# Attention phase: how the softmax reciprocals reach the PE matmul that spreads them over partitions

A Trainium2 kernel in raw Bass, reviewed for correctness before it was run.

## The reference

~~~python
import jax, jax.numpy as jnp
from jax import lax
import numpy as np
D_MODEL = 1024
BATCH = 1
SEQ = 2048
DEPTH = 1
C_CONV = 512
CONV_WIDTH = 31
N_HEADS = 8
HEAD_DIM = 64
H_IDX = 8
D_IDX = 64
TOPK_MAX = 256
Q_BLOCK = 128
D_FF = 2816
N_BRANCH = 2
RMS_EPS = 1e-6
LN_EPS = 1e-5
IN_SIZES = (2 * C_CONV, N_HEADS * HEAD_DIM, HEAD_DIM, HEAD_DIM, H_IDX * D_IDX, D_IDX, H_IDX, N_BRANCH * D_MODEL)
N_IN = 2 * C_CONV + N_HEADS * HEAD_DIM + 2 * HEAD_DIM + H_IDX * D_IDX + D_IDX + H_IDX + N_BRANCH * D_MODEL
kernel_name = "hybrid_conformer_conv_dsa_gated_block"
def _rmsnorm(x, g):
    x32 = x.astype(jnp.float32)
    y = x32 * lax.rsqrt(jnp.mean(x32 * x32, axis=-1, keepdims=True) + RMS_EPS)
    return (y * g.astype(jnp.float32)).astype(x.dtype)
def _layernorm(x, g, b):
    x32 = x.astype(jnp.float32)
    mu = jnp.mean(x32, axis=-1, keepdims=True)
    xc = x32 - mu
    y = xc * lax.rsqrt(jnp.mean(xc * xc, axis=-1, keepdims=True) + LN_EPS)
    return (y * g.astype(jnp.float32) + b.astype(jnp.float32)).astype(x.dtype)
def _alibi_slopes(n):
    return jnp.exp2(-8.0 * jnp.arange(1, n + 1, dtype=jnp.float32) / n)
def _split_cols(u):
    parts, off = [], 0
    for sz in IN_SIZES:
        parts.append(u[..., off:off + sz])
        off += sz
    return parts
def _conv_module(u, conv_w, conv_b, ln_g, ln_b, w_pw_out):
    a, gt = u[..., :C_CONV], u[..., C_CONV:]
    h = a * jax.nn.sigmoid(gt)
    h = lax.conv_general_dilated(
        h, conv_w[:, None, :].astype(h.dtype), window_strides=(1,),
        padding=[(CONV_WIDTH - 1, 0)],
        dimension_numbers=('NWC', 'WIO', 'NWC'), feature_group_count=C_CONV) + conv_b
    h = jax.nn.silu(_layernorm(h, ln_g, ln_b))
    return h @ w_pw_out
def _dsa_attention(q, k, v, q_idx, k_idx, w_idx, slopes):
    B, L = q.shape[0], q.shape[1]
    topk = min(TOPK_MAX, L // 4)
    nb = L // Q_BLOCK
    def to_blocks(a):
        return jnp.moveaxis(a.reshape((B, nb, Q_BLOCK) + a.shape[2:]), 1, 0)
    s_pos = jnp.arange(L)
    gather = jax.vmap(lambda table, ii: table[ii])
    def block(xs):
        start, qb, qib, wb = xs
        t = start + jnp.arange(Q_BLOCK)
        causal = s_pos[None, :] <= t[:, None]
        rel = jax.nn.relu(jnp.einsum('bqhd,bsd->bqhs', qib, k_idx))
        score = jnp.einsum('bqh,bqhs->bqs', wb, rel).astype(jnp.float32)
        score = jnp.where(causal[None], score, -jnp.inf)
        _, idx = lax.top_k(score, topk)
        k_sel = gather(k, idx)
        v_sel = gather(v, idx)
        att = jnp.einsum('bqhd,bqkd->bhqk', qb, k_sel).astype(jnp.float32) * (HEAD_DIM ** -0.5)
        dist = (t[None, :, None] - idx).astype(jnp.float32)
        att = att - slopes[None, :, None, None] * dist[:, None]
        valid = (idx <= t[None, :, None])[:, None]
        att = jnp.where(valid, att, -jnp.inf)
        p = jax.nn.softmax(att, axis=-1).astype(v.dtype)
        return jnp.einsum('bhqk,bqkd->bqhd', p, v_sel)
    starts = jnp.arange(nb, dtype=jnp.int32) * Q_BLOCK
    out = lax.map(block, (starts, to_blocks(q), to_blocks(q_idx), to_blocks(w_idx)))
    return jnp.moveaxis(out, 0, 1).reshape(B, L, N_HEADS * HEAD_DIM)
def setup_inputs(seed: int = 0) -> dict:
    key = jax.random.key(seed)
    ks = jax.random.split(key, 20)
    f32 = jnp.float32
    def nrm(k, shape, fan_in):
        return jax.random.normal(k, shape, f32) * (fan_in ** -0.5)
    def gain(k, shape):
        return 1.0 + 0.02 * jax.random.normal(k, shape, f32)
    return {
        "x": jax.random.normal(ks[0], (BATCH, SEQ, D_MODEL), f32),
        "norm_mix": gain(ks[1], (DEPTH, D_MODEL)),
        "w_in": nrm(ks[2], (DEPTH, D_MODEL, N_IN), D_MODEL),
        "b_gate": 0.02 * jax.random.normal(ks[3], (DEPTH, N_BRANCH * D_MODEL), f32),
        "conv_w": nrm(ks[4], (DEPTH, CONV_WIDTH, C_CONV), CONV_WIDTH),
        "conv_b": 0.02 * jax.random.normal(ks[5], (DEPTH, C_CONV), f32),
        "conv_ln_g": gain(ks[6], (DEPTH, C_CONV)),
        "conv_ln_b": 0.02 * jax.random.normal(ks[7], (DEPTH, C_CONV), f32),
        "w_conv_out": nrm(ks[8], (DEPTH, C_CONV, D_MODEL), C_CONV),
        "w_attn_out": nrm(ks[9], (DEPTH, N_HEADS * HEAD_DIM, D_MODEL), N_HEADS * HEAD_DIM),
        "w_out": nrm(ks[10], (DEPTH, D_MODEL, D_MODEL), D_MODEL),
        "norm_ffn": gain(ks[11], (DEPTH, D_MODEL)),
        "w_ffn_gate": nrm(ks[12], (DEPTH, D_MODEL, D_FF), D_MODEL),
        "w_ffn_up": nrm(ks[13], (DEPTH, D_MODEL, D_FF), D_MODEL),
        "w_ffn_down": nrm(ks[14], (DEPTH, D_FF, D_MODEL), D_FF),
        "norm_final": gain(ks[15], (D_MODEL,)),
    }
def reference(x, norm_mix, w_in, b_gate, conv_w, conv_b, conv_ln_g, conv_ln_b,
              w_conv_out, w_attn_out, w_out, norm_ffn, w_ffn_gate, w_ffn_up,
              w_ffn_down, norm_final):
    B, L, _ = x.shape
    slopes = _alibi_slopes(N_HEADS)
    for layer in range(DEPTH):
        h = _rmsnorm(x, norm_mix[layer])
        u = h @ w_in[layer]
        u_conv, u_q, u_k, u_v, u_qi, u_ki, u_wi, u_g = _split_cols(u)
        y_conv = _conv_module(u_conv, conv_w[layer], conv_b[layer], conv_ln_g[layer],
                              conv_ln_b[layer], w_conv_out[layer])
        q = u_q.reshape(B, L, N_HEADS, HEAD_DIM)
        q_idx = u_qi.reshape(B, L, H_IDX, D_IDX) * (D_IDX ** -0.5)
        w_idx = u_wi * (H_IDX ** -0.5)
        y_attn = _dsa_attention(q, u_k, u_v, q_idx, u_ki, w_idx, slopes) @ w_attn_out[layer]
        g = jax.nn.sigmoid(u_g + b_gate[layer])
        merged = g[..., :D_MODEL] * y_conv + g[..., D_MODEL:] * y_attn
        x = x + merged @ w_out[layer]
        hf = _rmsnorm(x, norm_ffn[layer])
        x = x + (jax.nn.silu(hf @ w_ffn_gate[layer]) * (hf @ w_ffn_up[layer])) @ w_ffn_down[layer]
    return _rmsnorm(x, norm_final)
_drawn_inputs = setup_inputs
def setup_inputs(seed=0):
    import zlib
    import numpy as np
    out = dict(_drawn_inputs(seed))
    spreads = {}
    factors = {'b_gate': 8.0,
     'conv_b': 4.221,
     'conv_ln_g': 6.853,
     'conv_ln_b': 8.0,
     'norm_ffn': 4.074,
     'norm_final': 2.862}
    for name, (base, spread) in spreads.items():
        noise = np.random.default_rng([zlib.crc32(name.encode()), seed]).standard_normal(out[name].shape)
        drawn = base * np.exp(spread * noise) if base else spread * noise
        out[name] = __import__('jax').numpy.asarray(drawn.astype(out[name].dtype))
    for name, factor in factors.items():
        out[name] = (out[name] * factor).astype(out[name].dtype)
    return out
~~~

## The kernel before

This version passed the check below.

Parts that the change does not touch are left out, as marked.

~~~python
import concourse.bass as bass
from concourse import mybir
from concourse.bass import ds
from contextlib import ExitStack
def build_block(nc, A):
    f32, f32r = mybir.dt.float32, mybir.dt.float32r
    i32 = mybir.dt.int32
    ALU, ACT, AX = mybir.AluOpType, mybir.ActivationFunctionType, mybir.AxisListType
    P = 128
    SEQ, D = A["x"].shape[1], A["x"].shape[2]
    CC = A["conv_b"].shape[1]
    TAPS = A["conv_w"].shape[1]
    DFF = A["w_ffn_gate"].shape[2]
    HEADS, DH, TOPK = 8, 64, 256
    RMS_EPS, LN_EPS = 1e-6, 1e-5
    ROWS = 512
    GROUPS = SEQ // ROWS
    RT = ROWS // P
    KD = D // P
    KC = CC // P
    NF = DFF // P
    PARTS = [8, 8, 6]
    assert sum(PARTS) == NF
    LN_MEAN, LN_VAR = (5, 4, 4, 4), (6, 5, 5, 5)
    MASKED = -3.0e37
    BIG = 1.0e30
    COL_A, COL_GT = 0, CC
    COL_Q = 2 * CC
    COL_KV = COL_Q + HEADS * DH
    COL_QI = COL_KV + 2 * DH
    COL_KIWI = COL_QI + HEADS * DH
    COL_GA = COL_KIWI + DH + HEADS
    COL_GB = COL_GA + D
    N_CONV, N_Q, N_GATE, N_CO = 2 * KC, 2 * HEADS * DH // P, KD, KC
    A_CONV, A_Q = 0, N_CONV
    A_KV = A_Q + N_Q
    A_KIWI = A_KV + 1
    A_GB = A_KIWI + 1
    A_GA = A_GB + N_GATE
    A_CO = A_GA + N_GATE
    KEYS_FIRST = [A_KIWI, *range(A_Q + 4, A_Q + 8), *range(N_CONV), *range(A_Q, A_Q + 4), *range(A_KV, A_KV + 1),
                  *range(A_GB, A_CO + N_CO)]
    LEN = {"A": A_CO + N_CO, "C": HEADS * DH // P + KD, "F": 3 * NF}
    ORDER = [("A", 0), ("C", 0)]
# ... lines 45 to 47 left out
    BASE, TOTAL = {}, 0
# ... lines 49 to 52 left out
    PLACE = {"A": 0, "C": LEN["A"], "F": LEN["A"] + LEN["C"]}
    KEPT = sum(LEN.values())
    PHASE_OF = [ph for ph in ORDER for _ in range(LEN[ph[0]])]
    FRESH = [g == 0 for _, g in PHASE_OF]
    NTH_FRESH = [sum(FRESH[:c]) for c in range(TOTAL)]
    SLOT = [(c - BASE[PHASE_OF[c]]) % (2 if FRESH[c] else 3) for c in range(TOTAL)]
    LANDING = [sum(not FRESH[b] and SLOT[b] == SLOT[c] for b in range(c)) for c in range(TOTAL)]
# ... lines 60 to 98 left out
    IDX_UNITS = [sum(HEADS * len(units(b)) for b in blocks(g) if picks(b)) for g in range(GROUPS)]
    BITS = 31
    SPLIT = RT // 2
    COUNT_DVE, COUNT_ACT = SEQ - TOPK, SEQ
    PICKED = [sum(picks(b) for b in blocks(g)) for g in range(GROUPS)]
# ... lines 104 to 110 left out
    wu_v = A["w_ffn_up"][0].rearrange("(k p) n -> p k n", p=P)
    wd_v = A["w_ffn_down"][0].rearrange("(k p) n -> p k n", p=P)
    gb_dram = nc.dram_tensor("gate_b_scratch", (GROUPS, P, KD, ROWS), f32, kind="Internal").ap()
    ma_dram = nc.dram_tensor("conv_branch_scratch", (GROUPS, P, KD, ROWS), f32, kind="Internal").ap()
    x1_dram = nc.dram_tensor("x1_scratch", (GROUPS, P, RT, D), f32, kind="Internal").ap()
    kept_dram = nc.dram_tensor("split_weights_scratch", (KEPT, P, 2, 1024), f32, kind="Internal").ap()
    qs_dram = nc.dram_tensor("q_scratch", (GROUPS, P, HEADS, ROWS), f32, kind="Internal").ap()
    ctx = ExitStack()
    with ctx:
        def sb(name, shape, dt):
            return ctx.enter_context(nc.sbuf_tensor(name, shape, dt))
        def region(first, second):
            with nc.sbuf_tensor(*first) as a:
                pass
            return a, sb(*second)
        def sem(name):
            return ctx.enter_context(nc.semaphore(name))
        attn, HT = region(("attn", [P, 2 * KD * ROWS], f32), ("HT", [P, 2, KD, ROWS], f32r))
        GAIN = attn[:, 6 * ROWS:8 * ROWS]
        NY = attn[:, KD * ROWS:2 * KD * ROWS].rearrange("p (t d) -> p t d", t=RT)
        att = attn[:, 0:4 * ROWS].rearrange("p (j n) -> p j n", j=4)
        bcs = attn[:, 4 * ROWS + 2 * P:4 * ROWS + 4 * P].rearrange("p (s n) -> p s n", s=2)
        pvl = attn[0:DH, 5 * ROWS:6 * ROWS].rearrange("p (s n) -> p s n", s=2)
        probs, HF = region(("probs", [P, 4 * SEQ], f32), ("HF", [P, 2, KD, ROWS], f32r))
        XR, QS = region(("XR", [P, RT, D], f32), ("QS", [P, HEADS, ROWS], f32r))
        YS, QI = region(("YS", [P, RT, D], f32), ("QI", [P, HEADS, ROWS], f32r))
        DIAG = YS[:, 0, 0:2 * P].rearrange("p (t n) -> p t n", t=2)
        M = QI[:, :, :].rearrange("p (m a) n -> p m (a n)", m=2)
        ATS = QI[:, :, :].rearrange("p (m a) n -> p m a n", m=2)
        KH = sb("KH", [P, SEQ], f32r)
        KL = sb("KL", [P, SEQ], f32r)
        IH = sb("IH", [P, SEQ], f32r)
        IL = sb("IL", [P, SEQ], f32r)
        VV = sb("VV", [P, SEQ // P, 2, DH], f32r)
        WS = sb("WS", [P, 2, 2, 1024], f32r)
        RAW, W3 = region(("RAW", [P, 2, 1024], f32), ("W3", [P, 2, 1024], f32r))
        TMP, PT = region(("TMP", [P, 4, 512], f32), ("PT", [P, 2, 2, 512], f32r))
        W_SIZE = KC * (ROWS + TAPS - 1) + KC * ROWS + KD * ROWS
        W, WR = region(("W", [P, W_SIZE], f32), ("WR", [P, W_SIZE], f32r))
        XA = W[:, 0:RT * D].rearrange("p (t d) -> p t d", t=RT)
        VECTORS = (RT + 2) * D
        GW = ROWS + TAPS - 1
        GLU = W[:, 0:KC * GW].rearrange("p (c n) -> p c n", c=KC)
        ACC = W[:, KC * GW:KC * GW + KC * ROWS].rearrange("p (c n) -> p c n", c=KC)
        SWISH = [WR[:, at:at + KC * ROWS].rearrange("p (c n) -> p c n", c=KC) for at in (0, KC * GW)]
        SGA = W[:, KC * GW + KC * ROWS:].rearrange("p (c n) -> p c n", c=KD)
        XF = W[:, KC * GW + KC * ROWS:].rearrange("p (t d) -> p t d", t=RT)
        SC = W[:, 0:RT * SEQ].rearrange("p (t n) -> p t n", t=RT)
        SC0 = probs[:, 0:RT * 2 * ROWS].rearrange("p (t n) -> p t n", t=RT)[:, :, ROWS:2 * ROWS]
        GB = W[:, 0:KD * ROWS].rearrange("p (c n) -> p c n", c=KD)
        MA = W[:, KD * ROWS:2 * KD * ROWS].rearrange("p (c n) -> p c n", c=KD)
        HIST = sb("HIST", [P, KC, TAPS - 1], f32)
        ident = sb("ident", [P, P], f32)
        meanm = sb("meanm", [P, P], f32)
        upper = sb("upper", [P, P], f32)
# ... lines 166 to 181 left out
        den = sb("den", [P, 4, 2], f32)
        rs = sb("rs", [P, 2, 2], f32)
        PS = ctx.enter_context(nc.psum_tensor("PS", [P, 8, 512], f32))
        TAPSUM = PS[:, 4:8, :]
        V_MIX, V_FFN, V_BG, V_CB, V_LG, V_LB = 0, 8, 16, 32, 36, 40
# ... lines 187 to 189 left out
        w_hi, w_lo, w_used = sem("w_hi"), sem("w_lo"), sem("w_used")
        consts_in, consts_pool, vec_psum, vec_ready = sem("consts_in"), sem("consts_pool"), sem("vec_psum"), sem("vec_ready")
        dstep, gstep = sem("dve_step"), sem("pool_step")
        x_rows = [sem(f"x_row{t}") for t in range(RT)]
        x_in, ssq_done, rstd_done, sqrt_done = sem("x_in"), sem("ssq_done"), sem("rstd_done"), sem("sqrt_done")
        eps_ready, root_done, diag_ready = sem("eps_ready"), sem("root_done"), sem("scaled_identity_ready")
        factors_ready, third_scaled, fourth_scaled = sem("factors_ready"), sem("third_row_scaled"), sem("fourth_row_scaled")
        xn_ready, xt_psum, t_hi, t_ready = sem("xn_ready"), sem("xt_psum"), sem("t_hi"), sem("t_ready")
        sig_done, glu_done, conv_step = sem("sig_done"), sem("glu_done"), sem("conv_step")
        q_hi, q_free = sem("q_hi"), sem("q_free")
        kv_copied, kv_psum, v_hi, v_ready = sem("kv_copied"), sem("kv_psum"), sem("v_hi"), sem("v_ready")
        acc_ready, mean_psum, sq_done, var_psum, ln_sqrt, ln_ready = (sem("acc_ready"), sem("mean_psum"), sem("sq_done"),
                                                                      sem("var_psum"), sem("ln_sqrt"), sem("ln_ready"))
        xc_ready, sw_done, sw_hi, sw_ready = sem("xc_ready"), sem("sw_done"), sem("sw_hi"), sem("sw_ready")
        gate_free, gb_stage, gb_out, ma_done, ma_out = sem("gate_free"), sem("gb_stage"), [sem("gb_out0"), sem("gb_out1")], sem("ma_done"), [sem("ma_out0"), sem("ma_out1")]
        qs_out, qs_first, qs_in = sem("qs_out"), sem("qs_first_rows_in"), [sem(f"qs_in{t}") for t in range(RT)]
        idx_psum, idx_relu, idx_sum, wi_psum, wi_copied = sem("idx_psum"), sem("idx_relu"), sem("idx_sum"), sem("wi_psum"), sem("wi_copied")
        bit_step, topk_done, dist_ready = sem("bit_step"), sem("topk_done"), sem("dist_ready")
        trial_ready, act_counted = sem("trial_ready"), sem("rows_counted_by_act")
        mark_step, marked0, marked, m0_ready, m_ready, s_psum, s_masked, exp_done = sem("mark_step"), sem("first_keys_marked"), sem("keys_marked"), sem("first_mask_ready"), sem("mask_ready"), sem("s_psum"), sem("scores_masked"), sem("exp_done")
        pt_psum, pt_hi, pt_ready, pt_used = sem("pt_psum"), sem("pt_hi"), sem("pt_ready"), sem("pt_used")
        recip_done, pv_psum, bc_done, att_done = sem("recip_done"), sem("pv_psum"), sem("bc_copied"), sem("att_done")
        att_summed = sem("att_summed")
        at_hi, at_ready = sem("at_hi"), sem("at_ready")
        gm_in, mg_sum, mg_hi, mg_ready = sem("gates_in"), sem("merged_sum"), sem("merged_hi"), sem("merged_ready")
        xr_in, wo_psum, x1_done, x1_out = sem("xr_in"), sem("wo_psum"), sem("x1_done"), sem("x1_out")
        x1_in, sg_done, up_done, h_prod, h_hi, h_ready = sem("x1_in"), sem("silu_done"), sem("up_copied"), sem("h_product"), sem("h_hi"), sem("h_ready")
        y_psum, y_copied, y_added, ny_done = sem("y_psum"), sem("y_copied"), sem("y_added"), sem("ny_done")
        gain_in, f_ssq, f_rstd, last_gained, f_gained, y_out = sem("gain_in"), sem("f_ssq"), sem("f_rstd"), sem("last_gained"), sem("f_gained"), sem("y_out")
        def norm_a(g):
            return max(0, 2 * g - 1)
        def norm_f(g):
            return min(2 * g + 2, 2 * GROUPS - 1)
        def ways(g):
            return (4, 2) if g < 2 else (2, 1)
        def prob(g, i, e):
            held = ways(g)[0]
            n = 2 * SEQ // held
            at = (i % held * 2 + e) * n
            return probs[:, at:at + n]
        def half_tiles(n):
            return min(n, 2 * ((n + 3) // 4))
        def slots(g):
# ... lines 233 to 240 left out
        PAIRS = RT * HEADS // 2
# ... lines 242 to 248 left out
        PT_BASE = [sum(len(slots(a)[0]) for a in range(g)) for g in range(GROUPS)]
        def parts_of(g):
            return (g + 2) // 2
        PART_BASE = [sum(2 * PAIRS * parts_of(a) for a in range(g)) for g in range(GROUPS)]
# ... lines 253 to 262 left out
        EXP_BASE = [sum((4 if halved(a) else 2) * PAIRS for a in range(g)) for g in range(GROUPS)]
# ... lines 264 to 276 left out
        MASK_BASE = [sum((RT - 1) * (a + 1) for a in range(g)) for g in range(GROUPS + 1)]
# ... lines 278 to 281 left out
        def _(sp):
# ... lines 283 to 340 left out
            for ph, g in ORDER:
# ... lines 342 to 370 left out
                else:
                    f0 = 0
                    for n in PARTS:
# ... lines 374 to 377 left out
                        if f0 + n == NF:
                            sp.wait_ge(w_used, c0 - 2 * n)
                            sp.dma_start(GAIN, A["norm_final"].rearrange("(a n) -> a n", a=1).to_broadcast([P, D])).then_inc(gain_in, 16)
                        for j in range(n):
                            load(c0 + j, (c0 + j) % 2, cols((c0 + j) % 2, 1), wd_v[:, f0 + j:f0 + j + 1, :])
# ... lines 383 to 394 left out
        def _(pool):
# ... lines 396 to 406 left out
            def lo_run(c0, n):
                for j in range(n):
                    lo(c0 + j, j % 2)
            chained(nc.gpsimd.memset(ident[:, :], 0.0))
            chained(nc.gpsimd.affine_select(out=ident[:, :], in_=ident[:, :], compare_op=ALU.not_equal, fill=1.0, base=0,
                                            pattern=[[-1, P]], channel_multiplier=1))
            nc.gpsimd.memset(meanm[:, :], 1.0 / CC)
# ... lines 414 to 416 left out
            def distances(g):
                if g > 0:
                    pool.wait_ge(topk_done, g + 1)
                nc.gpsimd.iota(dist[:, :], pattern=[[1, 512]], base=0, channel_multiplier=-1,
                               allow_small_or_imprecise_dtypes=True).then_inc(dist_ready, 1)
            def finish_row(g, t, gain):
                if gain:
# ... lines 424 to 428 left out
            def weigh(g, i):
# ... lines 430 to 432 left out
                pool.wait_ge(att_summed, n + 1)
                nc.gpsimd.tensor_tensor(out=out, in0=out, in1=bcs[:, n % 2, :], op=ALU.mult).then_inc(att_done, 2)
            def masks(g, t):
                for s, w in units(RT * g + t):
# ... lines 437 to 526 left out
        def _(act):
# ... lines 528 to 578 left out
            for ph, g in ORDER:
                c0 = BASE[ph, g]
                if ph == "A":
# ... lines 582 to 625 left out
                    def index_relus():
                        nonlocal idx_done
                        start = idx_done
                        for b in blocks(g):
                            if not picks(b):
                                continue
                            for h in range(HEADS):
                                for s, w in units(b):
# ... lines 634 to 637 left out
                                    nc.scalar.activation(TMP[:, idx_done % 4, 0:w], PS[:, idx_bank(g, n), 0:w],
                                                         ACT.Relu, scale=DH ** -0.5).then_inc(idx_relu, 1)
                                    idx_done += 1
                                    if g == 1 and 3 * KD - 1 in woven_steps(g, n - 1):
# ... lines 642 to 682 left out
                    nc.scalar.activation(VV[:, RT * g:RT * g + RT, 0, :],
                                         PS[:, 2, :].rearrange("p (t d) -> p t d", t=RT)[:, :, DH:2 * DH], ACT.Copy).then_inc(v_hi, 1)
                    for d in range(KD):
                        c = c0 + A_GA + d
# ... lines 687 to 721 left out
                elif ph == "C":
                    table, at = slots(g)
                    held, lag = ways(g)
                    U = g + 1
                    def bc_copy(k):
# ... lines 727 to 729 left out
                        n = PAIRS * g + i
                        act.wait_ge(pv_psum, n + 1)
                        if n >= 2:
                            act.wait_ge(att_done, 2 * (n - 1))
                        nc.scalar.activation(pvl[:, n % 2, :], PS[DH:P, 6 + n % 2, 0:2 * P], ACT.Copy)
                        nc.scalar.activation(bcs[:, n % 2, :], PS[:, 6 + n % 2, 2 * P:3 * P], ACT.Copy).then_inc(bc_done, 1)
                    def exponential(i, e, k0, k1):
                        row = prob(g, i, e)[:, k0 * P:k1 * P]
# ... lines 738 to 745 left out
                    for i in range(PAIRS + lag):
                        for e in range(2):
# ... lines 748 to 760 left out
                            if i < PAIRS:
                                tiles = RT * g + i // (HEADS // 2) + 1
                                act.wait_ge(s_masked, part(g, i, e, parts_of(g) - 1) + 1)
                                if e == 0 and i >= held:
                                    act.wait_ge(recip_done, PAIRS * g + i - held + 1)
                                exponential(i, e, 0, half_tiles(tiles) if halved(g) else tiles)
                    for k in range(len(table) - 3, len(table) - 1):
                        bc_copy(k)
                    for j in range(HEADS // 2):
                        if j == HEADS // 2 - 1:
                            bc_copy(len(table) - 1)
                        act.wait_ge(att_done, 2 * (PAIRS * (g + 1) - HEADS // 2 + j + 1))
                        nc.scalar.activation(ATS[:, 0, j, :], att_j(j), ACT.Copy).then_inc(at_hi, 1)
                    act.dma_start(XR[:, :, :], x_v[:, RT * g:RT * g + RT, :]).then_inc(xr_in, 16)
# ... lines 775 to 880 left out
        def _(dve):
# ... lines 882 to 910 left out
            def scaled_pairs(n, src, dst):
                first = 0 if n == 0 else 1
                chained(factors(n, 0))
                for r in range(2):
                    nc.vector.tensor_scalar(DIAG[:, r, :], ident[:, :], ssq[:, 2, r:r + 1], None, ALU.mult).then_inc(diag_ready, 1)
                factors(n, 1).then_inc(factors_ready, 1)
                dve.wait_ge(factors_ready, first + 1)
# ... lines 918 to 924 left out
            MARKS = 4
# ... lines 926 to 995 left out
            for ph, g in ORDER:
                c0 = BASE[ph, g]
                if ph == "A":
# ... lines 999 to 1070 left out
                    def search_begin():
# ... lines 1072 to 1077 left out
                        chained(nc.vector.tensor_scalar(flip[:, :], count[:, :], float(TOPK), -1.0, ALU.is_lt, ALU.mult))
                        ins = nc.vector.tensor_tensor(out=cand[:, :], in0=trial[:, 0:1].to_broadcast([P, RT]), in1=flip[:, :], op=ALU.bitwise_xor)
                        if split_counts(g):
                            ins.then_inc(trial_ready, 1)
# ... lines 1082 to 1084 left out
                    TURNS = 3 if split_counts(g) else len(chosen) + 2
                    def one_bit(i):
# ... lines 1087 to 1091 left out
                        turn(nc.vector.scalar_tensor_tensor(out=change[:, :], in0=count[:, :], scalar=float(TOPK),
                                                            in1=trial[:, ds(i, 1)].to_broadcast([P, RT]),
                                                            op0=ALU.is_lt, op1=ALU.mult))
                        turn(nc.vector.scalar_tensor_tensor(out=cand[:, :], in0=change[:, :],
                                                            scalar=trial[:, ds(i + 1, 1)],
                                                            in1=cand[:, :], op0=ALU.bitwise_xor, op1=ALU.bitwise_xor))
                    def one_bit_split(i):
# ... lines 1099 to 1106 left out
                        turn(nc.vector.scalar_tensor_tensor(out=change[:, :], in0=count[:, :], scalar=float(COUNT_DVE - TOPK),
                                                            in1=trial[:, ds(i, 1)].to_broadcast([P, RT]),
                                                            op0=ALU.is_gt, op1=ALU.mult))
                        nc.vector.scalar_tensor_tensor(out=cand[:, :], in0=change[:, :], scalar=trial[:, ds(i + 1, 1)],
# ... lines 1111 to 1145 left out
                    if g == 0:
# ... lines 1147 to 1149 left out
                        dve.wait_ge(wi_psum, 1)
                        nc.vector.tensor_copy(wi[:, :, :], PS[:, 1, :].rearrange("p (t d) -> p t d", t=RT)[:, :, DH:DH + HEADS]).then_inc(wi_copied, 1)
                        dve.wait_ge(wi_copied, 1)
                        index_rows()
# ... lines 1154 to 1184 left out
                    if g > 0:
                        nc.vector.tensor_copy(wi[:, :, :], PS[:, 3, :].rearrange("p (t d) -> p t d", t=RT)[:, :, DH:DH + HEADS])
                    nc.vector.tensor_tensor(out=VV[:, RT * g:RT * g + RT, 1, :],
                                            in0=PS[:, 2, :].rearrange("p (t d) -> p t d", t=RT)[:, :, DH:2 * DH],
                                            in1=VV[:, RT * g:RT * g + RT, 0, :].bitcast(f32), op=ALU.subtract).then_inc(v_ready, 1)
                    taps(TAPS - 8, TAPS - 1)
# ... lines 1191 to 1239 left out
                elif ph == "C":
                    table, at = slots(g)
                    held, lag = ways(g)
                    U = g + 1
                    def weigh(k):
# ... lines 1245 to 1248 left out
                        t, j = i // (HEADS // 2), i % (HEADS // 2)
                        dve.wait_ge(bc_done, n + 1)
                        for e in range(2):
                            ins = nc.vector.tensor_tensor(out=att[DH * e:DH * e + DH, j, t * P:(t + 1) * P],
                                                          in0=PS[0:DH, 6 + n % 2, e * P:(e + 1) * P],
                                                          in1=pvl[:, n % 2, e * P:(e + 1) * P], op=ALU.add)
                        ins.then_inc(att_summed, 1)
                    for i in range(PAIRS + lag):
# ... lines 1257 to 1259 left out
                        for e in range(2):
# ... lines 1261 to 1283 left out
                                for k in ks:
                                    w = table[k][2] * 2 * P
                                    dve.wait_ge(pt_hi, PT_BASE[g] + k + 1)
                                    nc.vector.tensor_tensor(out=pt_hl(g, k, len(table), 1, w), in0=PS[:, 4 + k % 2, 0:w],
                                                            in1=pt_hl(g, k, len(table), 0, w).bitcast(f32), op=ALU.subtract).then_inc(pt_ready, 1)
                                    if marking and step < MARKS:
                                        mark(t, RT * g + t, u_mark, step)
                                        step += 1
                                    weigh(k - 3)
                            if i >= lag:
                                if e == 0:
                                    n = PAIRS * g + i - lag
                                    dve.wait_ge(exp_done, exps_to(g, i - lag, 4))
                                    if n >= 2:
                                        dve.wait_ge(pv_psum, n - 1)
                                    total = den[:, (i - lag) % held, :]
                                    if halved(g):
                                        chained(nc.vector.tensor_tensor(out=rs[:, n % 2, :], in0=total, in1=den[:, (i - lag) % held + held, :],
                                                                        op=ALU.add))
                                        total = rs[:, n % 2, :]
                                    nc.vector.reciprocal(rs[:, n % 2, :], total).then_inc(recip_done, 1)
                        while marking and step < MARKS:
                            mark(t, RT * g + t, u_mark, step)
                            step += 1
                    for k in range(len(table) - 3, len(table) - 1):
                        weigh(k)
                    for j in range(HEADS // 2):
                        if j == HEADS // 2 - 1:
                            weigh(len(table) - 1)
                        dve.wait_ge(at_hi, HEADS // 2 * g + j + 1)
                        nc.vector.tensor_tensor(out=ATS[:, 1, j, :], in0=att_j(j), in1=ATS[:, 0, j, :].bitcast(f32),
                                                op=ALU.subtract).then_inc(at_ready, 1)
                    dve.wait_ge(gm_in, 32 * (g + 1))
                    if g > 0:
                        dve.wait_ge(y_out, 16 * RT * g)
                    for d in range(KD):
                        dve.wait_ge(w_used, c0 + d // 2 + 1)
                        chained(nc.vector.tensor_tensor(out=GB[:, d, :], in0=PS[:, d % 4, :], in1=GB[:, d, :], op=ALU.mult))
                        nc.vector.tensor_tensor(out=GB[:, d, :], in0=GB[:, d, :], in1=MA[:, d, :], op=ALU.add).then_inc(mg_sum, 1)
                        if d >= 1:
                            dve.wait_ge(mg_hi, KD * g + d)
                            nc.vector.tensor_tensor(out=HT[:, 1, d - 1, :], in0=GB[:, d - 1, :], in1=HT[:, 0, d - 1, :].bitcast(f32),
                                                    op=ALU.subtract).then_inc(mg_ready, 1)
# ... lines 1327 to 1360 left out
        def _(pe):
            mm = nc.tensor.matmul
            def transposed(n, src, k, bank):
                pe.wait_ge(xn_ready, RT * n)
                for t in range(RT):
                    ins = nc.tensor.transpose(PS[:, bank, t * P:(t + 1) * P], src[:, t, k * P:(k + 1) * P], ident[:, :])
                ins.then_inc(xt_psum, 1)
            def transposed_pairs(n, src, dst):
                first = 0 if n == 0 else 1
                for k in [*range(2, KD), 0, 1]:
                    if n == 0 and k == 0:
                        pe.wait_ge(vec_ready, 2)
                    for t in range(2):
                        pe.wait_ge(diag_ready, 2 * first + t + 1)
                        mm(PS[:, k, t * P:(t + 1) * P], src[:, t, k * P:(k + 1) * P], DIAG[:, t, :], start=True, stop=True)
                pe.wait_ge(third_scaled, first + 1)
                pe.wait_ge(fourth_scaled, first + 1)
                for k in range(KD):
                    for t in range(2, RT):
                        ins = nc.tensor.transpose(PS[:, k, t * P:(t + 1) * P], dst[:, t, k * P:(k + 1) * P], ident[:, :])
                    ins.then_inc(xt_psum, 1)
            def arrived(c):
# ... lines 1383 to 1386 left out
            def col_chunk(c, bank, src, ready=None, ready_at=0):
                arrived(c)
                for k in range(KD):
                    if ready is not None:
                        pe.wait_ge(ready, ready_at + k + 1)
                    wh, wl = (split(c, part)[:, k * P:(k + 1) * P] for part in range(2))
                    mm(PS[:, bank, :], wh, src[:, 0, k, :], start=k == 0, stop=False)
                    mm(PS[:, bank, :], wh, src[:, 1, k, :], start=False, stop=False)
                    ins = mm(PS[:, bank, :], wl, src[:, 0, k, :], start=False, stop=k == KD - 1)
                ins.then_inc(w_used, 1)
            def chunk_step(c, bank, src, i):
                if i == 0:
                    arrived(c)
                k, part = i // 3, i % 3
                ins = mm(PS[:, bank, :], split(c, part // 2)[:, k * P:(k + 1) * P], src[:, part % 2, k, :], start=i == 0, stop=i == 3 * KD - 1)
                if i == 3 * KD - 1:
                    ins.then_inc(w_used, 1)
            def half_chunk(c, banks, src, ready=None, ready_at=0):
                arrived(c)
                for e in range(2):
                    for k in range(KC):
# ... lines 1408 to 1410 left out
                        o = PS[:, banks[e], :]
                        mm(o, split(c, 0)[:, at], src(0, k), start=k == 0, stop=False)
                        mm(o, split(c, 0)[:, at], src(1, k), start=False, stop=False)
                        ins = mm(o, split(c, 1)[:, at], src(0, k), start=False, stop=k == KC - 1)
                ins.then_inc(w_used, 1)
            def row_chunk(c, src, k, first, last, order, row_done=None, held_by=None):
                arrived(c)
                for t in order:
                    if held_by is not None and t in held_by:
                        pe.wait_ge(*held_by[t])
                    for part in range(2):
                        lhs = src[:, part, k, t * P:(t + 1) * P]
                        for w_part in range(2 - part):
                            for half in range(2):
                                ins = mm(PS[:, 2 * t + half, :], lhs, split(c, w_part)[:, half * 512:(half + 1) * 512],
                                         start=first and part == 0 and w_part == 0, stop=last and part == 1)
                    if row_done is not None and t != order[-1]:
# ... lines 1428 to 1430 left out
            pe.wait_ge(consts_in, 16 * 7)
            nc.tensor.transpose(PS[:, 0, 0:44], vrow[:, :], ident[0:44, 0:44])
            for c in range(KC):
                ins = nc.tensor.transpose(PS[:, 1, 32 * c:32 * c + TAPS], cwrow[:, c * P:(c + 1) * P], ident[0:TAPS, 0:TAPS])
            ins.then_inc(vec_psum, 1)
            idx_done, h_done = 0, 0
            for ph, g in ORDER:
                c0 = BASE[ph, g]
                if ph == "A":
# ... lines 1440 to 1446 left out
                    def index_scores():
                        nonlocal idx_done
                        start = idx_done
                        for t, b in enumerate(blocks(g)):
                            if not picks(b):
                                continue
                            for h in range(HEADS):
                                for s, w in units(b):
# ... lines 1455 to 1464 left out
                                    o, lhs = PS[:, idx_bank(g, n), 0:w], QI[:, h, t * P:(t + 1) * P]
                                    mm(o, lhs, IH[:, s:s + w], start=True, stop=False)
                                    mm(o, lhs, IL[:, s:s + w], start=False, stop=True).then_inc(idx_psum, 1)
                                    idx_done += 1
                                    if g > 0:
# ... lines 1470 to 1479 left out
                    if g == 0:
# ... lines 1481 to 1487 left out
                        for t in range(RT):
                            ins = nc.tensor.transpose(PS[:, 1, t * P:(t + 1) * P], TMP[:, 3, t * P:(t + 1) * P], ident[:, :])
                        ins.then_inc(wi_psum, 1)
                        index_scores()
# ... lines 1492 to 1528 left out
                    for j in range(1 if g == 0 else 2):
                        for t in range(RT):
                            ins = nc.tensor.transpose(PS[:, 2 + j, t * P:(t + 1) * P], TMP[:, 2 + j, t * P:(t + 1) * P], ident[:, :])
                    ins.then_inc(kv_psum, 1)
                    for d in range(KD):
# ... lines 1534 to 1537 left out
                        if d == LN_MEAN[g]:
                            pe.wait_ge(acc_ready, g + 1)
                            for c in range(KC):
                                ins = mm(PS[:, 2, :], meanm[:, :], ACC[:, c, :], start=c == 0, stop=c == KC - 1)
                            ins.then_inc(mean_psum, 1)
                        elif d == LN_VAR[g]:
                            for c in range(KC):
                                pe.wait_ge(sq_done, KC * g + c + 1)
                                ins = mm(PS[:, 3, :], meanm[:, :], TMP[:, c, :], start=c == 0, stop=c == KC - 1)
                            ins.then_inc(var_psum, 1)
                        col_chunk(c0 + A_GA + d, d % 2, HT)
# ... lines 1549 to 1560 left out
                elif ph == "C":
# ... lines 1562 to 1565 left out
                    U = g + 1
                    def transposes(k):
# ... lines 1568 to 1573 left out
                        for a in range(tiles):
                            for e in range(2):
                                ins = nc.tensor.transpose(PS[:, 4 + k % 2, (2 * a + e) * P:(2 * a + e + 1) * P],
                                                          prob(g, i, e)[:, (k0 + a) * P:(k0 + a + 1) * P], ident[:, :])
                        ins.then_inc(pt_psum, 1)
                    def values(k):
                        if k < 0:
                            return
                        i, k0, tiles = table[k]
                        n = PAIRS * g + i
                        if k0 == 0 and n >= 2:
                            pe.wait_ge(att_summed, n - 1)
                        pe.wait_ge(pt_ready, PT_BASE[g] + k + 1)
                        o = PS[:, 6 + n % 2, 0:2 * P]
                        end = RT * g + i // (HEADS // 2)
                        for a in range(tiles):
                            v = VV[:, k0 + a, :, :].rearrange("p s d -> p (s d)")
                            p_hi, p_lo = (pt_hl(g, k, len(table), part, 4 * P)[:, a * 2 * P:(a + 1) * 2 * P] for part in range(2))
                            mm(o, v, p_hi, start=k0 + a == 0, stop=False)
                            ins = mm(o, v, p_lo, start=False, stop=k0 + a == end)
                        ins.then_inc(pt_used, 1)
                        if k0 + tiles == end + 1:
                            pe.wait_ge(recip_done, n + 1)
                            if n >= 2:
                                pe.wait_ge(bc_done, n - 1)
                            for e in range(2):
                                ins = mm(PS[DH * e:DH * e + DH, 6 + n % 2, 2 * P:3 * P], rs[:, n % 2, e:e + 1].to_broadcast([P, DH]),
                                         ident[:, :], start=True, stop=True)
                            ins.then_inc(pv_psum, 1)
                    for i in range(PAIRS + lag):
                        for e in range(2):
                            if i < PAIRS:
                                t, h = i // (HEADS // 2), 2 * (i % (HEADS // 2)) + e
                                if g > 0 and t == 0 and e == 0:
                                    pe.wait_ge(qs_in[h // 2] if h else qs_first, 16 * g)
                                elif g > 0 and t == 1 and h == 0:
                                    pe.wait_ge(qs_in[0], 16 * g)
                                lhs = QS[:, h, t * P:(t + 1) * P]
                            for v, ks in woven(g, i, e, lag, at):
                                if v is not None:
                                    r = part(g, i, e, v)
                                    s0, w0 = part_span(RT * g + t, v)
                                    if r >= PART_BASE[g] + 2:
                                        pe.wait_ge(s_masked, r - 1)
                                    elif g > 0:
                                        pe.wait_ge(ny_done, RT * (g - 1) + r - PART_BASE[g] + 1)
                                    for at_s in range(0, w0, 512):
                                        s, w = s0 + at_s, min(512, w0 - at_s)
                                        o = score_bank(r)[:, at_s:at_s + w]
                                        mm(o, lhs, KH[:, s:s + w], start=True, stop=False)
                                        ins = mm(o, lhs, KL[:, s:s + w], start=False, stop=True)
                                    ins.then_inc(s_psum, 1)
                                for k in ks:
# ... lines 1627 to 1670 left out
_INS = ["x", "norm_mix", "w_in", "b_gate", "conv_w", "conv_b", "conv_ln_g", "conv_ln_b", "w_conv_out", "w_attn_out",
        "w_out", "norm_ffn", "w_ffn_gate", "w_ffn_up", "w_ffn_down", "norm_final"]
def kernel(**inputs):
# ... lines 1674 to 1678 left out
    for name in _INS:
        a = np.ascontiguousarray(inputs[name])
        arrays[f"in_{name}"] = a
        aps[name] = nc.dram_tensor(f"in_{name}", a.shape, mybir.dt.from_np(a.dtype), kind="ExternalInput").ap()
    aps["out"] = nc.dram_tensor("out_0", arrays["in_x"].shape, mybir.dt.float32, kind="ExternalOutput").ap()
# ... lines 1684 to 1687 left out
~~~

## The change

The reciprocals of the softmax sums are broadcast across partitions by a matmul against the identity. Here VectorE first spreads each pair's two reciprocals into a dense [128, 128] tile `rsb`, double-buffered in a free strip of the attention region. One full-width matmul per pair then replaces two 64-column matmuls that took a zero-step broadcast of `rs` as the stationary operand. A new semaphore `rsb_ready` hands the tile from VectorE to PE.

~~~diff
--- before.py
+++ after.py
@@ -128,8 +128,9 @@
         attn, HT = region(("attn", [P, 2 * KD * ROWS], f32), ("HT", [P, 2, KD, ROWS], f32r))
         GAIN = attn[:, 6 * ROWS:8 * ROWS]
         NY = attn[:, KD * ROWS:2 * KD * ROWS].rearrange("p (t d) -> p t d", t=RT)
         att = attn[:, 0:4 * ROWS].rearrange("p (j n) -> p j n", j=4)
+        rsb = attn[:, 4 * ROWS:4 * ROWS + 2 * P].rearrange("p (s n) -> p s n", s=2)
         bcs = attn[:, 4 * ROWS + 2 * P:4 * ROWS + 4 * P].rearrange("p (s n) -> p s n", s=2)
         pvl = attn[0:DH, 5 * ROWS:6 * ROWS].rearrange("p (s n) -> p s n", s=2)
         probs, HF = region(("probs", [P, 4 * SEQ], f32), ("HF", [P, 2, KD, ROWS], f32r))
         XR, QS = region(("XR", [P, RT, D], f32), ("QS", [P, HEADS, ROWS], f32r))
@@ -207,9 +208,9 @@
         bit_step, topk_done, dist_ready = sem("bit_step"), sem("topk_done"), sem("dist_ready")
         trial_ready, act_counted = sem("trial_ready"), sem("rows_counted_by_act")
         mark_step, marked0, marked, m0_ready, m_ready, s_psum, s_masked, exp_done = sem("mark_step"), sem("first_keys_marked"), sem("keys_marked"), sem("first_mask_ready"), sem("mask_ready"), sem("s_psum"), sem("scores_masked"), sem("exp_done")
         pt_psum, pt_hi, pt_ready, pt_used = sem("pt_psum"), sem("pt_hi"), sem("pt_ready"), sem("pt_used")
-        recip_done, pv_psum, bc_done, att_done = sem("recip_done"), sem("pv_psum"), sem("bc_copied"), sem("att_done")
+        rsb_ready, recip_done, pv_psum, bc_done, att_done = sem("rsb_ready"), sem("recip_done"), sem("pv_psum"), sem("bc_copied"), sem("att_done")
         att_summed = sem("att_summed")
         at_hi, at_ready = sem("at_hi"), sem("at_ready")
         gm_in, mg_sum, mg_hi, mg_ready = sem("gates_in"), sem("merged_sum"), sem("merged_hi"), sem("merged_ready")
         xr_in, wo_psum, x1_done, x1_out = sem("xr_in"), sem("wo_psum"), sem("x1_done"), sem("x1_out")
@@ -1301,8 +1302,11 @@
                                         chained(nc.vector.tensor_tensor(out=rs[:, n % 2, :], in0=total, in1=den[:, (i - lag) % held + held, :],
                                                                         op=ALU.add))
                                         total = rs[:, n % 2, :]
                                     nc.vector.reciprocal(rs[:, n % 2, :], total).then_inc(recip_done, 1)
+                                    dve.wait_ge(recip_done, n + 1)
+                                    nc.vector.tensor_copy(rsb[:, n % 2, :].rearrange("p (f d) -> p f d", f=2),
+                                                          rs[:, n % 2, :].rearrange("p (f o) -> p f o", o=1).to_broadcast([P, 2, DH])).then_inc(rsb_ready, 1)
                         while marking and step < MARKS:
                             mark(t, RT * g + t, u_mark, step)
                             step += 1
                     for k in range(len(table) - 3, len(table) - 1):
@@ -1592,15 +1596,12 @@
                             mm(o, v, p_hi, start=k0 + a == 0, stop=False)
                             ins = mm(o, v, p_lo, start=False, stop=k0 + a == end)
                         ins.then_inc(pt_used, 1)
                         if k0 + tiles == end + 1:
-                            pe.wait_ge(recip_done, n + 1)
+                            pe.wait_ge(rsb_ready, n + 1)
                             if n >= 2:
                                 pe.wait_ge(bc_done, n - 1)
-                            for e in range(2):
-                                ins = mm(PS[DH * e:DH * e + DH, 6 + n % 2, 2 * P:3 * P], rs[:, n % 2, e:e + 1].to_broadcast([P, DH]),
-                                         ident[:, :], start=True, stop=True)
-                            ins.then_inc(pv_psum, 1)
+                            mm(PS[:, 6 + n % 2, 2 * P:3 * P], rsb[:, n % 2, :], ident[:, :], start=True, stop=True).then_inc(pv_psum, 1)
                     for i in range(PAIRS + lag):
                         for e in range(2):
                             if i < PAIRS:
                                 t, h = i // (HEADS // 2), 2 * (i % (HEADS // 2)) + e
~~~

## The check

The check is the build for the chip, then a run in the instruction-level simulator with its race detector on. The run must end, and the outputs must be finite and agree with the reference within bounds. The ways it can end:

A. it passes
B. a data race: two accesses to the same memory (SBUF, PSUM or DRAM) that nothing orders, a PSUM bank conflict among them
C. a semaphore race: a wait that different increments can meet, or an increment or clear that is not ordered with a wait and can change what the wait sees
D. deadlock or hang: instructions wait on each other for ever, whether the build finds the cycle, the simulator stops, or the run times out
E. NaN or inf turns up in an output or on the way
F. wrong values: finite, but they differ from the reference by more than the check allows
G. a read of memory that was never written or still holds another tile's data, or an access out of bounds
H. the build refuses the kernel: no space, an operand or instruction that the hardware rules do not allow, or a check of the builder such as low-precision accumulation
I. the chip stops the program with an error

## The review, before the run

**Layout and values.** The copy gives `rsb[p, n%2, f*64+d] = rs[p, n%2, f]`. With `ident` moving, `out[m, j] = sum_p rsb[p, m]*ident[p, j] = rs[j, m//64]`. The two old matmuls wrote the same thing: rows 0-63 from e=0 and rows 64-127 from e=1. Both operands are plain f32, as before, so there is no rounding change. The output is 128 fp32 columns within one bank. The shapes agree: the output view is [P, 2, 64] and the input is [P, 2, 1] broadcast to [P, 2, DH].

**Address overlap.** In columns of `attn`:
- `att` is 0-2048.
- `rsb` is 2048-2304.
- `bcs` is 2304-2560.
- `pvl` is 2560-3072.
- `GAIN` is 3072-4096.
- `NY` is 4096-8192.

The strip was a gap between `att` and `bcs`. It aliases only `HT[:, 0, 4, 0:256]`.

**HT before the first rsb write of a group.** PE reads HT in phase A. VectorE reaches the copy after `dve.wait_ge(exp_done, exps_to(g, i - lag, 4))`. ACT's exponentials wait on `s_masked`, which follows `s_psum` from PE score matmuls issued after phase A in PE program order. In group 0 VectorE computed HT's low half from its high half, so it is also ordered after ACT's earlier write there.

**HT after the last rsb read.** The merged high half overwrites `HT[:, 0, 4, :]`. It follows `mg_sum`, which VectorE raises only after `dve.wait_ge(w_used, c0 + d // 2 + 1)`. PE uses those weights after all its value matmuls. ACT has also waited on `pv_psum` for every pair in its broadcast copies.

**RAW on rs.** The reciprocal increments `recip_done`. The copy sits behind `dve.wait_ge(recip_done, n + 1)` with `n = PAIRS*g + i - lag` and one increment per pair, so the count is exact. This wait is needed, because same-engine order does not make a read after write safe. In the halved case the sum into `rs` is chained, so it is complete before the in-place reciprocal.

**RAW on rsb.** One `rsb_ready` increment per pair meets `pe.wait_ge(rsb_ready, n + 1)`. Only VectorE increments it, in order. The total is 64 for 4 groups of 16 pairs.

**WAR on rsb and rs.** Slot n%2 was last used by pair n-2. VectorE waits `pv_psum >= n-1` before its reciprocal work on pair n. That increment sits on the matmul that read pair n-2's `rsb`, and that matmul itself waited for the copy out of `rs`. For n=2 the wait is `pv_psum >= 1`, which is pair 0 done.

**PSUM banks 6 and 7.** The value group is closed by `stop=k0 + a == end` before the reciprocal matmul. Its `start=True` clears written bits on all four quadrants, exactly as the two old matmuls did together, and leaves the data. The Trainium skill's PSUM page states that first_mm clears bits rather than bytes. Bank reuse is still guarded by `pe.wait_ge(bc_done, n - 1)` and `att_summed`. ACT reads after `pv_psum`, and VectorE reads after `bc_done`, so the two do not meet in a bank.

**Other recip_done users.** ACT still waits on it before reusing a `den`/`probs` slot. The increment stays on the reciprocal, which is the reader of `den`, except in the halved case, where the chained sum before it reads `den`. PE's new wait is strictly later than the old one, so no ordering is lost.

**Deadlock.** The new edge runs from the reciprocal to the copy to PE. Between the two VectorE instructions there is only a wait on VectorE's own earlier increment, so no cycle is added.

**Build.** One more semaphore makes a little over 110 in the visible list, against the 256 on the core, of which some are reserved. The copy has one SBUF input, so there is no quadrant mismatch. The stationary operand is now dense, 128 by 128.

**Least trusted place.** This is the alias of `rsb` with `HT[:, 0, 4, :]`, because the phase A users of HT are partly out of view. The neighbouring `bcs` and `att` already rely on the same hand-over from HT and back. The 3-D `to_broadcast` is the second doubt; it only gives a trailing size-1 dimension step zero.

Chances: A 91%, B 4%, C 1%, D 1%, E 0.5%, F 1%, G 0.5%, H 1%, I 0%.

Forecast: A

## The result

The version passed the check. It also gave the right result on a Trainium2 chip.

## An earlier try

An earlier version of this change was refused by the build:

~~~text
AssertionError: matmul: the stationary operand (lhsT) lowers to [[4, 128], [1, 2], [0, 64]], which must be a [K, M] pattern with exactly one free dimension (got 3 dims including the partition dim); slice or rearrange lhsT so its free dims merge (the compiler back end: "RHS AP can only have one free dimension")
  line 1682, in kernel: build_block(nc, aps)
  line 1360, in build_block: @block.tensor
  line 1626, in _: values(k - 2)
  line 1600, in values: mm(PS[:, 6 + n % 2, 2 * P:3 * P], both, ident[:, :], start=True, stop=True).then_inc(pv_psum, 1)
~~~

From that version to this one:

~~~diff
--- before.py
+++ after.py
@@ -123,18 +123,19 @@
             with nc.sbuf_tensor(*first) as a:
                 pass
             return a, sb(*second)
         def sem(name):
             return ctx.enter_context(nc.semaphore(name))
         attn, HT = region(("attn", [P, 2 * KD * ROWS], f32), ("HT", [P, 2, KD, ROWS], f32r))
         GAIN = attn[:, 6 * ROWS:8 * ROWS]
         NY = attn[:, KD * ROWS:2 * KD * ROWS].rearrange("p (t d) -> p t d", t=RT)
         att = attn[:, 0:4 * ROWS].rearrange("p (j n) -> p j n", j=4)
+        rsb = attn[:, 4 * ROWS:4 * ROWS + 2 * P].rearrange("p (s n) -> p s n", s=2)
         bcs = attn[:, 4 * ROWS + 2 * P:4 * ROWS + 4 * P].rearrange("p (s n) -> p s n", s=2)
         pvl = attn[0:DH, 5 * ROWS:6 * ROWS].rearrange("p (s n) -> p s n", s=2)
         probs, HF = region(("probs", [P, 4 * SEQ], f32), ("HF", [P, 2, KD, ROWS], f32r))
         XR, QS = region(("XR", [P, RT, D], f32), ("QS", [P, HEADS, ROWS], f32r))
         YS, QI = region(("YS", [P, RT, D], f32), ("QI", [P, HEADS, ROWS], f32r))
         DIAG = YS[:, 0, 0:2 * P].rearrange("p (t n) -> p t n", t=2)
         M = QI[:, :, :].rearrange("p (m a) n -> p m (a n)", m=2)
         ATS = QI[:, :, :].rearrange("p (m a) n -> p m a n", m=2)
         KH = sb("KH", [P, SEQ], f32r)
@@ -202,19 +203,19 @@
                                                                       sem("var_psum"), sem("ln_sqrt"), sem("ln_ready"))
         xc_ready, sw_done, sw_hi, sw_ready = sem("xc_ready"), sem("sw_done"), sem("sw_hi"), sem("sw_ready")
         gate_free, gb_stage, gb_out, ma_done, ma_out = sem("gate_free"), sem("gb_stage"), [sem("gb_out0"), sem("gb_out1")], sem("ma_done"), [sem("ma_out0"), sem("ma_out1")]
         qs_out, qs_first, qs_in = sem("qs_out"), sem("qs_first_rows_in"), [sem(f"qs_in{t}") for t in range(RT)]
         idx_psum, idx_relu, idx_sum, wi_psum, wi_copied = sem("idx_psum"), sem("idx_relu"), sem("idx_sum"), sem("wi_psum"), sem("wi_copied")
         bit_step, topk_done, dist_ready = sem("bit_step"), sem("topk_done"), sem("dist_ready")
         trial_ready, act_counted = sem("trial_ready"), sem("rows_counted_by_act")
         mark_step, marked0, marked, m0_ready, m_ready, s_psum, s_masked, exp_done = sem("mark_step"), sem("first_keys_marked"), sem("keys_marked"), sem("first_mask_ready"), sem("mask_ready"), sem("s_psum"), sem("scores_masked"), sem("exp_done")
         pt_psum, pt_hi, pt_ready, pt_used = sem("pt_psum"), sem("pt_hi"), sem("pt_ready"), sem("pt_used")
-        recip_done, pv_psum, bc_done, att_done = sem("recip_done"), sem("pv_psum"), sem("bc_copied"), sem("att_done")
+        rsb_ready, recip_done, pv_psum, bc_done, att_done = sem("rsb_ready"), sem("recip_done"), sem("pv_psum"), sem("bc_copied"), sem("att_done")
         att_summed = sem("att_summed")
         at_hi, at_ready = sem("at_hi"), sem("at_ready")
         gm_in, mg_sum, mg_hi, mg_ready = sem("gates_in"), sem("merged_sum"), sem("merged_hi"), sem("merged_ready")
         xr_in, wo_psum, x1_done, x1_out = sem("xr_in"), sem("wo_psum"), sem("x1_done"), sem("x1_out")
         x1_in, sg_done, up_done, h_prod, h_hi, h_ready = sem("x1_in"), sem("silu_done"), sem("up_copied"), sem("h_product"), sem("h_hi"), sem("h_ready")
         y_psum, y_copied, y_added, ny_done = sem("y_psum"), sem("y_copied"), sem("y_added"), sem("ny_done")
         gain_in, f_ssq, f_rstd, last_gained, f_gained, y_out = sem("gain_in"), sem("f_ssq"), sem("f_rstd"), sem("last_gained"), sem("f_gained"), sem("y_out")
         def norm_a(g):
             return max(0, 2 * g - 1)
@@ -1296,18 +1297,21 @@
                                     dve.wait_ge(exp_done, exps_to(g, i - lag, 4))
                                     if n >= 2:
                                         dve.wait_ge(pv_psum, n - 1)
                                     total = den[:, (i - lag) % held, :]
                                     if halved(g):
                                         chained(nc.vector.tensor_tensor(out=rs[:, n % 2, :], in0=total, in1=den[:, (i - lag) % held + held, :],
                                                                         op=ALU.add))
                                         total = rs[:, n % 2, :]
                                     nc.vector.reciprocal(rs[:, n % 2, :], total).then_inc(recip_done, 1)
+                                    dve.wait_ge(recip_done, n + 1)
+                                    nc.vector.tensor_copy(rsb[:, n % 2, :].rearrange("p (f d) -> p f d", f=2),
+                                                          rs[:, n % 2, :].rearrange("p (f o) -> p f o", o=1).to_broadcast([P, 2, DH])).then_inc(rsb_ready, 1)
                         while marking and step < MARKS:
                             mark(t, RT * g + t, u_mark, step)
                             step += 1
                     for k in range(len(table) - 3, len(table) - 1):
                         weigh(k)
                     for j in range(HEADS // 2):
                         if j == HEADS // 2 - 1:
                             weigh(len(table) - 1)
                         dve.wait_ge(at_hi, HEADS // 2 * g + j + 1)
@@ -1587,23 +1591,22 @@
                         o = PS[:, 6 + n % 2, 0:2 * P]
                         end = RT * g + i // (HEADS // 2)
                         for a in range(tiles):
                             v = VV[:, k0 + a, :, :].rearrange("p s d -> p (s d)")
                             p_hi, p_lo = (pt_hl(g, k, len(table), part, 4 * P)[:, a * 2 * P:(a + 1) * 2 * P] for part in range(2))
                             mm(o, v, p_hi, start=k0 + a == 0, stop=False)
                             ins = mm(o, v, p_lo, start=False, stop=k0 + a == end)
                         ins.then_inc(pt_used, 1)
                         if k0 + tiles == end + 1:
-                            pe.wait_ge(recip_done, n + 1)
+                            pe.wait_ge(rsb_ready, n + 1)
                             if n >= 2:
                                 pe.wait_ge(bc_done, n - 1)
-                            both = rs[:, n % 2, :].rearrange("p (f o) -> p f o", o=1).to_broadcast([P, 2, DH])
-                            mm(PS[:, 6 + n % 2, 2 * P:3 * P], both, ident[:, :], start=True, stop=True).then_inc(pv_psum, 1)
+                            mm(PS[:, 6 + n % 2, 2 * P:3 * P], rsb[:, n % 2, :], ident[:, :], start=True, stop=True).then_inc(pv_psum, 1)
                     for i in range(PAIRS + lag):
                         for e in range(2):
                             if i < PAIRS:
                                 t, h = i // (HEADS // 2), 2 * (i % (HEADS // 2)) + e
                                 if g > 0 and t == 0 and e == 0:
                                     pe.wait_ge(qs_in[h // 2] if h else qs_first, 16 * g)
                                 elif g > 0 and t == 1 and h == 0:
                                     pe.wait_ge(qs_in[0], 16 * g)
                                 lhs = QS[:, h, t * P:(t + 1) * P]
~~~

## Which parts matter

Each of these was run through the same check:

- the change without its part at lines 1305 to 1305 (from `while marking and step < MARKS:`) of the kernel before: deadlocked ("DeadlockException: Deadlock detected! / simulate(): machine quiescent with 28 timeline(s) still parked — deadlock: /   core 0 I-1315: parked on SemWait { wait: SyncWait { sync_type: semaphore, id: 193, ant_name: Some("att_summed"), wait_mode: sem_ge_imm, wait_value: Some(1), wait_reg: None }, receive_overhead_ns: 8 }")
- the change without its part at lines 1596 to 1602 (from `pe.wait_ge(recip_done, n + 1)`) of the kernel before: passed the check

## Why

**The operand's shape.** The earlier try gave the matmul a zero-step view of `rs` and the build refused it: "the stationary operand (lhsT) lowers to [[4, 128], [1, 2], [0, 64]]". The steps 1 and 0 cannot merge into one free dimension. This version lets VectorE take the two-level broadcast as an input and write it out densely. `rsb[:, n % 2, :]` is then 128 adjacent columns, one free dimension. The two old matmuls were legal because `rs[:, n % 2, e:e + 1].to_broadcast([P, DH])` has only one free step, 0.

**The values.** Column `f*64+d` of the slot holds `rs[p, n%2, f]`. With `ident` moving, output row m holds the reciprocals of head m//64 of the pair along j. The old pair of matmuls put the same rows at `DH * e`. Swapping the two inner dimensions of the copy would interleave the heads and give finite wrong numbers (not run).

**From reciprocal to copy to PE.** In code order VectorE does the reciprocal with `.then_inc(recip_done, 1)`, then `dve.wait_ge(recip_done, n + 1)`, then the copy with `.then_inc(rsb_ready, 1)`. PE has `pe.wait_ge(rsb_ready, n + 1)` before its matmul. Each semaphore gains one per pair, 16 per group, and n counts over all groups. The Trainium skill's page "VectorE: DVE Perf Modes" reports stale reads between consecutive VectorE instructions with no semaphore, so the middle wait is not decoration. A version without that wait was not run, nor was one where PE waits on `recip_done` but reads `rsb`; the second would let PE read before the copy has finished.

**The run without the VectorE part.** PE's wait comes in code order before the matmul that raises `pv_psum`, and no instruction raises `rsb_ready`. PE therefore stops at pair 0. ACT's `act.wait_ge(pv_psum, n + 1)` precedes its rise of `bc_done`, and VectorE's `dve.wait_ge(bc_done, n + 1)` precedes its rise of `att_summed`, so neither rise can happen. The message names a wait for `att_summed` at 1. PE's own wait for that value belongs to n = 2, behind its stop, so the named waiter is most likely Pool's `pool.wait_ge(att_summed, n + 1)` for pair 0. The message does not name the engine.

**The run without the PE part passed.** The old matmuls read `rs` while VectorE still wrote `rsb`, which nothing read. So the new writes into the strip collide with nothing the check saw. It also shows that the new matmul form is not needed for right values.

**Slot reuse.** Two pairs later VectorE has passed `dve.wait_ge(pv_psum, n - 1)`, and that increment is on the matmul that read this slot. A single slot without a new wait could let VectorE overwrite columns PE had not yet loaded (not run).

**The strip.** Columns 2048 to 2304 of `attn` lie between `att` and `bcs`, outside `pvl`, `GAIN` and `NY`. They alias the first half of `HT[:, 0, 4, :]`, which is handed over as for its neighbours. A start 256 columns later would have landed on `bcs` (not run).

**PSUM.** The value group ends with `stop=k0 + a == end` before the `start=True` matmul in the same bank, so clearing the bits there harms no open sum. `pe.wait_ge(bc_done, n - 1)` still protects columns 256 to 383 from being overwritten before ACT has copied them.

The evidence does not show whether the change is faster, and some lines that use `HT` are left out.

## On a chip

Nothing about the chip is left open for right values in the one run reported: it gave the right result on a Trainium2 chip. That a simulator pass alone would leave VectorE's read after its own write worth testing rests on the vector-engine page, which measured stale reads without a semaphore; here `dve.wait_ge(recip_done, n + 1)` stands between the two. Speed on the chip is open, since nothing shown measures it.

## The review in hindsight

The forecast was right. The deciding steps were the exact count on `recip_done` and `rsb_ready`, and the reuse argument: "Slot n%2 was last used by pair n-2. VectorE waits `pv_psum >= n-1`". The run without the VectorE part deadlocked, which agrees with PE stopping on the new semaphore when nothing raises it, though the message names only a wait for `att_summed`.

The place named as least trusted, the alias with `HT[:, 0, 4, :]`, held. The run that kept the copy but not the new matmul supports the write side of it, and the full run adds the read side.

The build paragraph said "The stationary operand is now dense, 128 by 128" and stopped there. It did not say that the build requires exactly one free dimension there, which is the very point on which the earlier try was refused. That is a thin spot in the reasoning and not an error in the forecast.

## What to carry to other kernels

When a broadcast view becomes a matmul's stationary operand, count its free dimensions after merging: one zero step passed, while a step of 1 followed by a step of 0 was refused by the build. A dense staging copy on VectorE cures this, but it brings its own handshake, so the consumer must wait for the copy to finish, and the count it waits for must match how often the semaphore is raised. For a staging buffer with two slots, find the wait that proves the consumer of two trips ago has finished, and add one if there is none. Put a semaphore wait between a VectorE write and the next VectorE read of it.
